# A change to a kernel

A Trainium2 kernel in raw Bass. Each change is traced through the code before it is run; then its result is given, and at the end why.

## The inputs

From the reference program:

~~~python
D_MODEL = 1024
BATCH = 1
SEQ = 512
DEPTH = 1
CHUNK = 64
Q_BLOCK = 128
A_HEADS = 8
A_HEAD_DIM = 64
A_WIDTH = A_HEADS * A_HEAD_DIM
B_HEADS = 8
B_Q_RANK = 256
B_KV_RANK = 128
B_NOPE = 64
B_ROPE = 32
B_V_DIM = 64
B_WIDTH = B_HEADS * B_V_DIM
ROPE_BASE = 10000.0
FFN_HIDDEN = 2816
NORM_EPS = 1e-6
NEG_INF = -1e30
IN_SIZES = (A_WIDTH, A_WIDTH, A_WIDTH, A_HEADS, B_Q_RANK, B_KV_RANK, B_ROPE, D_MODEL, D_MODEL)
IN_WIDTH = 3 * A_WIDTH + A_HEADS + B_Q_RANK + B_KV_RANK + B_ROPE + 2 * D_MODEL
NSA_HEADS = 16
NSA_KV_GROUPS = 2
NSA_HEADS_PER_GROUP = NSA_HEADS // NSA_KV_GROUPS
NSA_HEAD_DIM = 64
CMP_BLOCK = 32
CMP_STRIDE = 16
CMP_HIDDEN = 256
SLC_BLOCK = 64
SLC_TOPN = 16
WINDOW = 512
ROPE_THETA = 500000.0
ROPE_DIM = NSA_HEAD_DIM // 4
FORCED_SCORE = 1.0e4
RET_HEADS = 8
RET_KEY_DIM = 64
RET_VAL_DIM = 128
RET_CHUNK = 128
RET_ROPE_THETA = 10000.0
D_FF = 2816
EPS = 1e-6
GN_EPS = 1e-5
NEG_INF_2 = -1e30
NSA_Q_W = NSA_HEADS * NSA_HEAD_DIM
D_IN = sum(IN_WIDTHS)
def setup_inputs(seed=0):
    out = dict(first_inputs(seed))
    for name, value in second_inputs(seed + 1).items():
        if name != "x":
            out[name + "_2"] = value
    return out
def setup_inputs(seed=0):
    import zlib
    import numpy as np
    out = dict(_drawn_inputs(seed))
    spreads = {}
    factors = {'q_a_norm_g': 8.0,
     'kv_a_norm_g': 6.924,
     'b_gate': 8.0,
     'ffn1_norm_2': 5.867,
     'mix_norm_2': 4.389,
     'cmp_pos_emb_2': 52.201,
     'ret_gn_gain_2': 23.613,
     'ffn2_norm_2': 20.52,
     'final_norm_2': 22.416}
    for name, (base, spread) in spreads.items():
        noise = np.random.default_rng([zlib.crc32(name.encode()), seed]).standard_normal(out[name].shape)
        drawn = base * np.exp(spread * noise) if base else spread * noise
        out[name] = __import__('jax').numpy.asarray(drawn.astype(out[name].dtype))
    for name, factor in factors.items():
        out[name] = (out[name] * factor).astype(out[name].dtype)
    return out
~~~

## The kernel

This version passes the check below. Parts that the changes do not touch are left out, as marked.

~~~python
from contextlib import ExitStack
import numpy as np
import concourse.bass as bass
from concourse import mybir
P = 128
D = 1024
S = 512
KT = D // P
TB = S // P
FF = 2816
FT = FF // P
RING = 4
LOOKAHEAD = 2
CW = KT * P
EPS = 1e-6
GN_EPS = 1e-5
OFF = [P * (b * (b + 1) // 2) for b in range(TB + 1)]
# ... lines 18 to 52 left out
def build_program(nc, stream, xt, cols, tables, rows, decays, pos, w2, out):
    top = ExitStack()
    with top:
# ... lines 56 to 65 left out
        w_hi = sb("w_hi", [P, RING, CW], F32R, 8 * K)
        w_lo = sb("w_lo", [P, RING, CW], F32R, 24 * K)
        x = sb("x", [P, KT, S], F32, 40 * K)
        xn_hi = sb("xn_hi", [P, KT, S], F32R, 56 * K)
        xn_lo = sb("xn_lo", [P, KT, S], F32R, 72 * K)
# ... lines 71 to 88 left out
        banks = [top.enter_context(nc.psum_tensor(f"bank{b}", [P, S], F32)) for b in range(8)]
# ... lines 90 to 92 left out
        used = sem("chunks_used")
# ... lines 94 to 121 left out
        def mm3(to, a_hi, a_lo, b_hi, b_lo, start=True, stop=True):
            nc.tensor.matmul(to, a_hi, b_hi, start=start, stop=False, skip_group_check=True)
            nc.tensor.matmul(to, a_hi, b_lo, start=False, stop=False, skip_group_check=True)
            return nc.tensor.matmul(to, a_lo, b_hi, start=False, stop=stop, skip_group_check=True)
        def mm2(to, both, first, second, start=True, stop=True):
            nc.tensor.matmul(to, both, first, start=start, stop=False, skip_group_check=True)
            return nc.tensor.matmul(to, both, second, start=False, stop=stop, skip_group_check=True)
        def tile_chunk(slot, to, b_hi, b_lo, at=0, tiles=KT, normed=None):
# ... lines 130 to 143 left out
        def scaled_parts(gain):
            m, b = norm_sems, count_up(scaled=KT, hi=KT, lo=KT)
            def act_part(act):
# ... lines 147 to 149 left out
            def dve_part(dve):
                for k in range(KT):
                    if k >= 4:
                        dve.wait_ge(m["lo"], b["lo"] + k - 3)
                    nc.vector.scalar_tensor_tensor(squares[:, k % 4, :], x[:, k, :], col[:, gain + k:gain + k + 1],
                                                   norm_r[:], ALU.mult, ALU.mult).then_inc(m["scaled"], 1)
            def pool_part(pool):
# ... lines 157 to 178 left out
        def feed_forward(name, factor, gain, source_done, banks_free, joint=None, closing=None, summing=False):
# ... lines 180 to 189 left out
            def pe_part(pe):
# ... lines 191 to 280 left out
            def act_part(act):
# ... lines 282 to 305 left out
                def highs(t, i):
                    act.wait_ge(s["product"], 2 * i + (b + t + 3))
                    nc.scalar.activation(h_hi[:, bass.ds(i * 2 * S + t * S, S)], hid[:, t, :],
                                         ACT.Copy).then_inc(s["hi"], 1)
# ... lines 310 to 342 left out
            def dve_part(dve):
# ... lines 344 to 413 left out
            def pool_part(pool):
# ... lines 415 to 469 left out
        def score_bank(qb):
            return (banks[0][:, 0:P], banks[1][:, 0:2 * P], banks[0][:, P:S], banks[2][:])[qb]
        def at_least(eng, s, n, base=0):
            if n > 0:
                eng.wait_ge(s, n + base)
        att_sems = {k: sem(f"att_{k}") for k in ("staged_hi", "staged_lo", "v_hi", "v_lo", "scored", "biased", "negated",
                                                 "exp", "inverse", "scaled", "turned", "hi", "lo", "summed", "half",
                                                 "out", "cleared", "mask")}
        atts = dict.fromkeys(att_sems, 0)
# ... lines 479 to 508 left out
        def attention(q_raw, k_raw, v_raw, y_tile, scale, latent, fg):
            s, z = att_sems, dict(atts)
            for k, n in dict(staged_hi=16 if latent else 8, staged_lo=16 if latent else 8, v_hi=4, v_lo=4, scored=32,
                             biased=32, negated=8, exp=32, inverse=8, scaled=32, turned=32, hi=32, lo=32, summed=32, half=8, out=8,
                             cleared=8).items():
# ... lines 514 to 516 left out
            def score(pe, h):
                r = slice(0, P) if latent else slice(64 * (h % 2), 64 * (h % 2) + 64)
                pe.wait_ge(s["staged_lo"], 2 * (h + 1 if latent else h // 2 + 1) + z["staged_lo"])
                for place_of, qb in enumerate(SCORE_ORDER):
                    at_least(pe, s["biased"], 4 * (h - 1) + max(place_of, 1) + 1, z["biased"])
                    at, n = slice(qb * P, (qb + 1) * P), (qb + 1) * P
                    last = mm3(score_bank(qb), qs_hi[r, at], qs_lo[r, at], ks_hi[r, 0:n], ks_lo[r, 0:n], True, latent)
                    if not latent:
                        last = nc.tensor.matmul(score_bank(qb)[:, qb * P:n], ident_r[:], tri_r[:], start=False,
                                                stop=True, skip_group_check=True)
                    last.then_inc(s["scored"], 1)
            def units_pe(pe):
# ... lines 529 to 536 left out
                def values(h, kb):
                    if kb == 0:
                        at_least(pe, s["out"], h - 1, z["out"])
                        pe.wait_ge(s["v_lo"], h // 2 + 1 + z["v_lo"])
                    pe.wait_ge(s["lo"], 4 * h + kb + 1 + z["lo"])
                    at = slice(KOFF[kb], KOFF[kb + 1])
                    mm2(banks[6 + h % 2][:, kb * P:S], vs[:, kb, h % 2, :], pt_hi[:, at], pt_lo[:, at], kb == 0,
                        kb == TB - 1).then_inc(s["summed"], 1)
                def fill(slot, tiles):
                    for k in tiles:
                        w = slice(k * P, (k + 1) * P)
                        last = mm3(banks[3][:], w_hi[:, slot, w], w_lo[:, slot, w], xn_hi[:, k, :], xn_lo[:, k, :],
                                   k == 0, k == KT - 1)
                    return last
                for h in range(HEADS1):
# ... lines 552 to 558 left out
                    fill(slot, range(4, KT)).then_inc(used, 1)
# ... lines 560 to 563 left out
            def stage(act, h):
                tile = h if latent else h // 2
                at_least(act, s["scored"], 4 * h, z["scored"])
                nc.scalar.activation(qs_hi[:], q_raw[:, tile, :], ACT.Copy).then_inc(s["staged_hi"], 1)
                nc.scalar.activation(ks_hi[krows, :], k_raw[krows, tile, :], ACT.Copy).then_inc(s["staged_hi"], 1)
            def stage_low(pool, h):
                tile = h if latent else h // 2
                pool.wait_ge(s["staged_hi"], 2 * tile + 1 + z["staged_hi"])
                nc.gpsimd.tensor_tensor(qs_lo[:], q_raw[:, tile, :], qs_hi[:], ALU.subtract).then_inc(s["staged_lo"], 1)
                pool.wait_ge(s["staged_hi"], 2 * tile + 2 + z["staged_hi"])
                if latent:
                    pool.wait_ge(s["staged_lo"], 2 * tile + 1 + z["staged_lo"])
                nc.gpsimd.tensor_tensor(ks_lo[krows, :], k_raw[krows, tile, :], ks_hi[krows, :],
                                        ALU.subtract).then_inc(s["staged_lo"], 1)
                if latent:
                    pool.wait_ge(s["staged_lo"], 2 * tile + 2 + z["staged_lo"])
            def pair(i):
                return v_raw[:, :, i * P:(i + 1) * P].rearrange("p t (j d) -> p t j d", j=2)
            def stage_v(act, i):
                at_least(act, s["summed"], 8 * i, z["summed"])
                nc.scalar.activation(vs[:, :, :, 0:64], pair(i), ACT.Copy).then_inc(s["v_hi"], 1)
# ... lines 585 to 594 left out
            def output(act, h):
                act.wait_ge(s["summed"], 4 * h + 4 + z["summed"])
                r, other = halves(h % 2)
                nc.scalar.activation(y1[r, h // 2 + y_tile, :], banks[6 + h % 2][other, :], ACT.Copy).then_inc(s["half"], 1)
            def joined(dve, h):
                dve.wait_ge(s["half"], h + 1 + z["half"])
                r, to = halves(h % 2)[0], h // 2 + y_tile
                apart(dve)
                nc.vector.tensor_tensor(y1[r, to, :], y1[r, to, :], banks[6 + h % 2][r, :], ALU.add).then_inc(s["out"], 1)
            def units_act(act, between):
                def highs(h, blocks):
                    for kb in blocks:
                        act.wait_ge(s["turned"], 4 * h + kb + 1 + z["turned"])
                        at_least(act, s["summed"], 4 * (h - 1) + kb + 1, z["summed"])
                        nc.scalar.activation(pt_hi[:, KOFF[kb]:KOFF[kb + 1]], banks[4 + kb % 2][:, 0:S - kb * P],
                                             ACT.Copy).then_inc(s["hi"], 1)
                for h in range(HEADS1):
# ... lines 612 to 625 left out
                    act.wait_ge(s["cleared"], h + 1 + z["cleared"])
                    act.dma_start(g1_d[gate0 + h], gate_out[:, h % 2, :]).then_inc(g1_saved, 16)
                output(act, HEADS1 - 1)
            def biased(dve, h):
                for place_of, qb in enumerate(SCORE_ORDER):
                    dve.wait_ge(s["scored"], 4 * h + max(place_of, 1) + 1 + z["scored"])
# ... lines 632 to 637 left out
                    nc.vector.tensor_tensor_reduce(prob[:, h % 2, scores_rows(qb)], score_bank(qb), bias, 1.0, -3.0e38,
                                                   ALU.add, ALU.max, top_s[:, n:n + 1]).then_inc(s["biased"], 1)
                dve.wait_ge(s["biased"], 4 * h + 4 + z["biased"])
# ... lines 641 to 652 left out
            def units_dve(dve, between):
                for h in range(HEADS1):
# ... lines 655 to 669 left out
                    nc.vector.tensor_tensor(gate_out[:, h % 2, :], banks[3][:], norm_r[:], ALU.mult).then_inc(s["cleared"], 1)
# ... lines 671 to 682 left out
        def mixer1():
# ... lines 684 to 703 left out
            def pe_part(pe):
                pair_by_parts(pe, fq, (banks[0], banks[1]), xn_hi, xn_lo, (m["hi"], nb["hi"]), (m["low"], nb["low"]))
                for j in range(2, 8):
# ... lines 707 to 717 left out
                    last.then_inc(used, 1)
                pe.wait_ge(consts_in, 80)
                pe.wait_ge(consts_made, 2)
                for j in range(3):
                    slot = ready(pe, fc, j)
                    pe.wait_ge(a["qk"], j + 2)
                    tile_chunk(slot, banks[1 + j][:], xn_hi, xn_lo).then_inc(used, 1)
# ... lines 725 to 730 left out
                tile_chunk(slot, banks[0][:], xn_hi, xn_lo).then_inc(used, 1)
# ... lines 732 to 740 left out
                for j in range(4):
# ... lines 742 to 748 left out
                    last.then_inc(used, 1)
# ... lines 750 to 780 left out
                for j in range(4):
                    slot = ready(pe, fu, (0, 1, 2, 3)[j])
                    if j == 0:
                        pe.wait_ge(m["lo"], b["lo"] + 3)
                        pe.wait_ge(s["biased"], 32 + az["biased"])
                        pe.wait_ge(s["cleared"], 8 + az["cleared"])
                    if j in (0, 3):
                        for n in range(4):
# ... lines 789 to 791 left out
                            last.then_inc(a["ready"] if n < 3 else used, 1)
                    if j == 1:
                        for n in range(8):
# ... lines 795 to 804 left out
                            last.then_inc(a["ready"] if n < 7 else used, 1)
                    if j == 2:
                        for tb in range(TB):
# ... lines 808 to 811 left out
                            last.then_inc(a["ready"] if tb < 3 else used, 1)
# ... lines 813 to 819 left out
            def act_part(act):
# ... lines 821 to 860 left out
                nc.scalar.activation(lft_hi[:], banks[3][:, 0:32], ACT.Copy).then_inc(a["lft_hi"], 1)
# ... lines 862 to 869 left out
                def negated(h):
                    act.wait_ge(a["cum"], h + 1)
                    nc.scalar.activation(negc[:, h, :], banks[CUM_BANK[h]][:], ACT.Copy).then_inc(a["negc"], 1)
# ... lines 873 to 882 left out
                def between_a(act, h):
                    for k in ((0, 1) if h == 4 else (2,) if h == 5 else ()):
                        act.wait_ge(m["scaled"], b["scaled"] + k + 1)
                        nc.scalar.activation(c_hi[:, k, :], y1[:, 4 + k, :], ACT.Copy).then_inc(m["hi"], 1)
                    if h == 6:
                        act.wait_ge(s["scored"], 32 + az["scored"])
                        nc.scalar.activation(ks_hi[rotated, :], y1[rotated, 7, :], ACT.Copy).then_inc(a["sin"], 1)
# ... lines 890 to 892 left out
                def key(n):
                    made(act, 1, n, 8, 3)
                    nc.scalar.activation(mk[:, n, :], banks[(n + 4) % 8][:], ACT.Copy).then_inc(a["mk"], 1)
# ... lines 896 to 912 left out
                def highs_of_y(act, k):
                    act.wait_ge(s["staged_lo"], 2 * (k + 1) + bz["staged_lo"])
                    act.wait_ge(s["out"], (2 * k + 2 + az["out"]) if k < 4 else (2 * (k - 4) + 2 + bz["out"]))
                    nc.scalar.activation(y1_hi[:, k, :], y1[:, k, :], ACT.Copy).then_inc(merge_sems["y_hi"], 1)
                b_act(act, between_b)
                highs_of_y(act, 7)
            def dve_part(dve):
# ... lines 920 to 1035 left out
            def pool_part(pool):
# ... lines 1037 to 1096 left out
        def merged_out(pe, s, c0, fo, m_hi, m_lo, first_gated=0):
            slots = [ready(pe, fo, j) for j in range(2)]
            at_least(pe, s["gated"], first_gated, c0["gated"] + 4)
            for tiles in (range(KT - 1), range(KT - 1, KT)):
                for j in range(2):
# ... lines 1102 to 1108 left out
                    if KT - 1 in tiles:
                        last.then_inc(used, 1)
            for j in range(2, KT):
                slot = ready(pe, fo, j)
                pe.wait_ge(s["x"], j + 1 + c0["x"])
                tile_chunk(slot, banks[j % 4][:], m_hi, m_lo).then_inc(used, 1)
        def merge_one():
# ... lines 1116 to 1120 left out
            def pe_part(pe):
                pe.wait_ge(att_sems["biased"], atts["biased"])
                pe.wait_ge(att_sems["cleared"], atts["cleared"])
# ... lines 1124 to 1134 left out
                for T in range(2):
                    half(T, slots[T], 1).then_inc(used, 1)
                for T in range(2, KT):
                    slot = ready(pe, fm, T)
                    if T == 2:
                        pe.wait_ge(att_sems["lo"], atts["lo"])
                    if T == 3:
                        pe.wait_ge(att_sems["out"], atts["out"])
# ... lines 1143 to 1145 left out
                    half(T, slot, 1).then_inc(used, 1)
                merged_out(pe, s, c0, fo, m1_hi, m1_lo, 12)
            def act_part(act):
                act.wait_ge(g1_saved, 16 * 16)
                act.dma_start(x[:], xt.rearrange("p (k s) -> p k s", s=S)).then_inc(x_back, 16)
                def high_of_sum(T):
                    act.wait_ge(s["sum"], T + 1 + c0["sum"])
                    nc.scalar.activation(m1_hi[:, T, :], m1_temp(T, 0), ACT.Copy).then_inc(s["hi"], 1)
# ... lines 1154 to 1165 left out
            def dve_part(dve):
                dve.sem_inc(s["gated"], 4)
                for T in range(KT):
                    ahead(low_part, dve, fm, T)
                    dve.wait_ge(s["gate"], 2 * (T + 1) + c0["gate"])
                    finished(dve, fm, T)
                    for g in range(2):
                        nc.vector.tensor_tensor(m1_temp(T, g), m1_temp(T, g), banks[2 * (T % 4) + g][:], ALU.mult
                                                ).then_inc(s["gated"], 1)
                dve.sem_inc(s["x"], 4)
                dve.wait_ge(x_back, 16)
                for j in range(KT):
                    ahead(low_part, dve, fo, j)
                    finished(dve, fo, j)
                    nc.vector.tensor_tensor(x[:, j, :], x[:, j, :], banks[j % 4][:], ALU.add).then_inc(s["x"], 1)
            def pool_part(pool):
# ... lines 1182 to 1234 left out
        rq_hi = sb("rq_hi", [P, S], F32R, A0 + 48 * K)
        rq_lo = sb("rq_lo", [P, S], F32R, A0 + 50 * K)
        rk_hi = sb("rk_hi", [P, S], F32R, A0 + 52 * K)
        rk_lo = sb("rk_lo", [P, S], F32R, A0 + 54 * K)
# ... lines 1239 to 1241 left out
        gm_out = sb("gm_out", [P, 2, S], F32, A0 + 96 * K)
        weighted = sb("weighted", [P, OFF[TB]], F32, A0 + 101 * K)
# ... lines 1244 to 1254 left out
        def spill(name, dt, tiles=KT):
# ... lines 1256 to 1267 left out
        def mixer2(n_mix2, x_done):
# ... lines 1269 to 1288 left out
            def cmp_act(act):
# ... lines 1290 to 1293 left out
                for kv in range(2):
                    act.wait_ge(ck_copied, kv + 1)
                    for half in range(2):
                        r, other = (slice(64 * h, 64 * h + 64) for h in (half, 1 - half))
                        nc.scalar.activation(ck[r, 2 * kv + 1, :], ck[other, 2 * kv, :], ACT.Copy).then_inc(ck_crossed, 1)
# ... lines 1299 to 1312 left out
            def pe_part(pe):
                for j in range(2):
# ... lines 1315 to 1321 left out
                    last.then_inc(used, 1)
                slot = ready(pe, fg, 0)
                tile_chunk(slot, banks[3][:], xn_hi, xn_lo).then_inc(used, 1)
# ... lines 1325 to 1346 left out
                def kq_chunk(n):
# ... lines 1348 to 1352 left out
                    tile_chunk(slot, bank_of(n)[:], xn_hi, xn_lo).then_inc(used, 1)
                pe.wait_ge(*ck_done)
                for c in range(8):
# ... lines 1356 to 1379 left out
                    last.then_inc(used, 1)
# ... lines 1381 to 1384 left out
            def act_part(act):
# ... lines 1386 to 1397 left out
                for j in range(2):
                    ahead(high_part, act, fv, j)
                    act.wait_ge(t["blk"], 8 * (j + 1))
                    nc.scalar.activation(blk_parts[:, j, :, 0, :], blk[:, j], ACT.Copy).then_inc(t["hi"], 1)
# ... lines 1402 to 1427 left out
            def dve_part(dve):
# ... lines 1429 to 1484 left out
            def pool_part(pool):
# ... lines 1486 to 1520 left out
            prepare = (act_part, pe_part, dve_part, pool_part)
            return [cmp, prepare, nsa_out[:4]], nsa_out[4]
        def sparse_attention(start):
            s = {k: sem(f"nsa_{k}") for k in ("k_hi", "k_lo", "v_hi", "v_lo", "q_hi", "q_lo", "q_done", "guard",
                                              "c_scored", "c_dve", "c_exp", "c_turned", "c_hi", "c_lo", "zero",
                                              "cleared", "r_swapped", "r_sines", "r_done", "rv_turned", "rv_hi", "rv_lo")}
            s.update({k: att_sems[k] for k in ("scored", "biased", "negated", "exp", "inverse", "scaled", "turned", "hi", "lo",
                                               "summed", "half", "out")})
            z = atts
            fn = FIRST["b2_nsa"]
            UNITS = 32
            units = [(0, 0), (0, 1), (1, 0), (1, 1)]
            def summed_by(unit):
                return 18 * (unit // 4) + (5, 9, 14, 18)[unit % 4]
            lower, upper = slice(0, 64), slice(64, P)
# ... lines 1536 to 1542 stand in the diff
                def score(U):
                    j, m = units[U % 4]
                    if U % 16 < 2:
                        pe.wait_ge(s["k_lo"], k_ready(U // 16, m))
                    if U % 4 == 0:
                        pe.wait_ge(s["q_done"], 2 * (U // 4 + 1))
                    for n, qb in enumerate(SCORE_ORDER):
                        at_least(pe, s["biased"], 4 * (U - 1) + max(n, 1) + 1, z["biased"])
                        at = slice(qb * P, (qb + 1) * P)
                        mm2(score_bank(qb), nq[:, j, at], nk_a[:, m, 0:(qb + 1) * P], nk_b[:, m, 0:(qb + 1) * P]
                            ).then_inc(s["scored"], 1)
                def turn(U, kb):
                    at_least(pe, s["lo"], 4 * U + kb - 1, z["lo"])
# ... lines 1556 to 1561 left out
                def values(U, kb):
                    m = units[U % 4][1]
                    pe.wait_ge(s["lo"], 4 * U + kb + 1 + z["lo"])
                    at = slice(KOFF[kb], KOFF[kb + 1])
                    mm2(banks[6][:, kb * P:S], nvs[:, kb, m, :], npt_hi[:, at], npt_lo[:, at], False,
                        m == 1 and kb == TB - 1).then_inc(s["summed"], 1)
                def compressed_scores(i):
                    pe.wait_ge(s["q_done"], 2 * i + 2)
                    pe.wait_ge(s["k_lo"], k_ready(i // 4, "kc"))
                    at_least(pe, s["rv_lo"], i)
# ... lines 1572 to 1577 left out
                def compressed_turn(i, j):
                    if j == 0:
                        pe.wait_ge(s["c_dve"], 10 * i + 10)
                    at_least(pe, s["c_lo"], 2 * i + j)
# ... lines 1582 to 1585 left out
                def compressed_values(i, j):
# ... lines 1587 to 1589 left out
                    at_least(pe, s["out"], 2 * i + j, z["out"])
                    mm2(banks[6][:], vcs[:], cpt_hi[:], cpt_lo[:], True, False).then_inc(s["summed"], 1)
                def retained_values(i):
                    pe.wait_ge(s["cleared"], 4 * i + 1)
# ... lines 1594 to 1599 left out
                def fill(slot, tiles):
                    for k in tiles:
                        w = slice(k * P, (k + 1) * P)
                        last = mm3(banks[3][:], w_hi[:, slot, w], w_lo[:, slot, w], xn_hi[:, k, :], xn_lo[:, k, :],
                                   k == 0, k == KT - 1)
                    return last
                compressed_scores(0)
                score(0)
                score(1)
                pe.wait_ge(q["out"], 14)
                for U in range(UNITS):
# ... lines 1611 to 1618 left out
                    at_least(pe, s["cleared"], U)
                    fill(slot, range(0, 4))
                    turn(U, 2)
                    turn(U, 3)
                    fill(slot, range(4, KT)).then_inc(used, 1)
                    if u == 0:
                        compressed_turn(i, 0)
                    if u == 2 and i < 7:
# ... lines 1627 to 1632 stand in the diff
                        values(U, kb)
                retain[1](pe)
            def high_k(g):
                for m in range(2):
                    k = nqk[:, g + 8 + 2 * m, :]
                    nc.scalar.activation(nk_a[lower, m, :], k[lower], ACT.Copy).then_inc(s["k_hi"], 1)
                    nc.scalar.activation(nk_b[upper, m, :], k[upper], ACT.Copy).then_inc(s["k_hi"], 1)
            def high_kc(g):
                k = kc_raw[:, g * 32:(g + 1) * 32]
                nc.scalar.activation(kc_a[lower, :], k[lower], ACT.Copy).then_inc(s["k_hi"], 1)
                nc.scalar.activation(kc_b[upper, :], k[upper], ACT.Copy).then_inc(s["k_hi"], 1)
            def high_v(g):
                for m in range(2):
                    nc.scalar.activation(nvs[:, :, m, 0:64], nv[:, :, g * 64 + 128 * m:g * 64 + 128 * m + 64], ACT.Copy
                                         ).then_inc(s["v_hi"], 1)
            def high_vc(g):
                nc.scalar.activation(vcs[:, 0:64], vc_raw[:, g, 0:64], ACT.Copy).then_inc(s["v_hi"], 1)
            def high_q(i):
                for j in range(2):
                    r = halves(j)[0]
                    nc.scalar.activation(nq[r, j, :], nqk[r, i, :], ACT.Copy).then_inc(s["q_hi"], 1)
            def cross_q(act, i):
                for j in range(2):
                    r, other = halves(j)
                    act.wait_ge(s["q_lo"], 2 * i + j + 1)
                    nc.scalar.activation(nq[other, j, :], q_low[r, :], ACT.Copy).then_inc(s["q_done"], 1)
            def low_q(pool, i):
                if i == 0:
                    pool.wait_ge(x_saved, 16)
                at_least(pool, s["q_done"], 2 * i)
# ... lines 1663 to 1667 left out
            def low_k(pool, g, base):
                for m in range(2):
                    k = nqk[:, g + 8 + 2 * m, :]
                    for n, (r, to, hi) in enumerate(((lower, nk_b, nk_a), (upper, nk_a, nk_b))):
# ... lines 1672 to 1674 left out
            def low_kc(pool, g, base):
                k = kc_raw[:, g * 32:(g + 1) * 32]
                for n, (r, to, hi) in enumerate(((lower, kc_b, kc_a), (upper, kc_a, kc_b))):
# ... lines 1678 to 1690 left out
            def act_part(act):
# ... lines 1692 to 1713 left out
                def highs(U, blocks):
                    for kb in blocks:
                        act.wait_ge(s["turned"], 4 * U + kb + 1 + z["turned"])
                        if U:
                            act.wait_ge(s["summed"], summed_by(U - 1) - 3 + kb + z["summed"])
                        nc.scalar.activation(npt_hi[:, KOFF[kb]:KOFF[kb + 1]],
                                             banks[4 + kb % 2][:, 0:S - kb * P], ACT.Copy).then_inc(s["hi"], 1)
                def compressed_high(i, j):
                    act.wait_ge(s["c_turned"], 2 * i + j + 1)
                    at_least(act, s["summed"], 18 * i + (1 if j else -8), z["summed"])
                    nc.scalar.activation(cpt_hi[:], banks[7][:], ACT.Copy).then_inc(s["c_hi"], 1)
                def retained_high(i):
                    act.wait_ge(s["rv_turned"], i + 1)
                    at_least(act, rv_saved, 32 * i)
                    nc.scalar.activation(rv_hi_out[:], banks[7][:], ACT.Copy).then_inc(s["rv_hi"], 1)
                def output(i, j):
                    act.wait_ge(s["summed"], summed_by(4 * i + 2 * j + 1) + z["summed"])
                    r, other = halves(j)
                    nc.scalar.activation(a_raw[r, i, :], banks[6][other, :], ACT.Copy).then_inc(s["half"], 1)
                def save(U):
# ... lines 1734 to 1737 left out
                    if saved:
                        at_least(act, saved, 16 * i)
                    apart(act)
                    nc.scalar.activation(to[:], banks[3][:], function).then_inc(s["cleared"], 1)
                    if saved:
                        act.wait_ge(s["cleared"], U + 1)
# ... lines 1744 to 1748 left out
                for U in range(UNITS):
                    i, u = U // 4, U % 4
                    highs(U, (0, 1))
# ... lines 1752 to 1761 left out
                    if U + 1 < UNITS:
                        exps(U + 1, (0, 1, 2))
                    highs(U, (2, 3))
                    if u == 2 and i < 7:
                        cross_q(act, i + 1)
                    if U + 1 < UNITS:
# ... lines 1768 to 1781 left out
                        act.dma_start(rv_hi_d[i], rv_hi_out[:].bitcast(F32)).then_inc(rv_saved, 16)
                        act.wait_ge(s["rv_lo"], i + 1)
                        act.dma_start(rv_lo_d[i], rv_lo_out[:].bitcast(F32)).then_inc(rv_saved, 16)
                    if U == 30:
# ... lines 1786 to 1792 stand in the diff
                dve.wait_ge(t["gates"], 1)
                def biased(U):
                    for place_of, qb in enumerate(SCORE_ORDER):
                        dve.wait_ge(s["scored"], 4 * U + max(place_of, 1) + 1 + z["scored"])
                        if place_of == 0:
                            at_least(dve, s["turned"], 4 * (U - 1), z["turned"])
# ... lines 1799 to 1801 left out
                        nc.vector.tensor_tensor_reduce(nprob[:, U % 2, scores_rows(qb)], score_bank(qb),
                                                       bias_tri[:, S - width:S], 1.0, -3.0e38, ALU.add, ALU.max,
                                                       top_s[:, n:n + 1]).then_inc(s["biased"], 1)
                    dve.wait_ge(s["biased"], 4 * U + 4 + z["biased"])
# ... lines 1806 to 1829 left out
                def joined(i, j):
                    dve.wait_ge(s["half"], 2 * i + j + 1 + z["half"])
                    r = halves(j)[0]
                    apart(dve)
                    nc.vector.tensor_tensor(a_raw[r, i, :], a_raw[r, i, :], banks[6][r, :], ALU.add).then_inc(s["out"], 1)
# ... lines 1835 to 1868 left out
                def rotate(i):
                    finished(dve, fn, 4 * i + 1)
                    at_least(dve, s["r_done"], i)
                    apart(dve)
                    nc.vector.stream_shuffle(r_swap[:], banks[3][:], SWAP16).then_inc(s["r_swapped"], 1)
                    nc.vector.tensor_tensor(r_qk[:, i, :], banks[3][:], ret_c[:], ALU.mult).then_inc(s["cleared"], 1)
                compressed_shift(0)
                biased(0)
                scaled(0)
                for U in range(UNITS):
# ... lines 1879 to 1881 left out
                    if U + 1 < UNITS:
                        biased(U + 1)
                    lows(U, (0, 1))
                    if u == 0:
                        compressed_scale(i)
                        if i:
                            joined(i - 1, 1)
# ... lines 1889 to 1895 left out
                    if u == 2:
                        joined(i, 0)
                    if U + 1 < UNITS:
                        scaled(U + 1)
# ... lines 1900 to 1907 stand in the diff
                    if i < 7:
                        low_q(pool, i + 1)
                    if i == 3:
                        low_kc(pool, 1, 6)
                        low_k(pool, 1, 8)
                    if i == 7:
                        first_pool(pool)
                    pool.wait_ge(s["r_swapped"], i + 1)
                    nc.gpsimd.tensor_tensor(r_swap[:], r_swap[:], ret_s[:], ALU.mult).then_inc(s["r_sines"], 1)
                    pool.wait_ge(s["cleared"], 4 * i + 2)
# ... lines 1918 to 1923 left out
                retain[3](pool)
            staged = (high_q, high_k, high_kc, high_v, high_vc, low_q, low_k, low_kc, low_v, low_vc, centring, cross_q)
            return act_part, pe_part, dve_part, pool_part, retain[4], staged
        def retention(nsa):
            s = {k: sem(f"ret_{k}") for k in ("staged_hi", "staged_lo", "scored", "weighted", "hi", "lo", "summed",
                                              "out", "square", "var", "root", "recip", "done", "gated", "cleared")}
            decay_in, rv_in = ([sem(f"ret_{n}_in{k}") for k in range(2)] for n in ("decay", "rv"))
            gr_in, r_low = sem("ret_gr_in"), sem("b2_r_low")
            y = merge_sems
            y0 = merges["y"]
# ... lines 1934 to 1939 stand in the diff
                return (banks[0][:], banks[1][:, 0:384], banks[2][:, 0:256], banks[1][:, 384:S])[kb]
            def high_qk(act, pair):
                at_least(act, s["scored"], 8 * pair)
                act.wait_ge(nsa["r_done"], 5 + pair)
                nc.scalar.activation(rq_hi[:], r_qk[:, pair, :], ACT.Copy).then_inc(s["staged_hi"], 1)
                nc.scalar.activation(rk_hi[:], r_qk[:, 4 + pair, :], ACT.Copy).then_inc(s["staged_hi"], 1)
            def low_qk(pool, pair):
                for n, (to, hi) in enumerate(((rq_lo, rq_hi), (rk_lo, rk_hi))):
                    pool.wait_ge(s["staged_hi"], 2 * pair + n + 1)
                    nc.gpsimd.tensor_tensor(to[:], r_qk[:, 4 * n + pair, :], hi[:], ALU.subtract).then_inc(s["staged_lo"], 1)
            def decay_to(pool, h):
                if h < 2:
                    pool.wait_ge(nsa["v_hi"], 6)
                    pool.wait_ge(nsa["v_lo"], 6)
                else:
                    pool.wait_ge(s["weighted"], 4 * (h - 1))
                pool.dma_start(decay[:, h % 2, :], decays[h]).then_inc(decay_in[h % 2], 16)
            def first_act(act):
                high_qk(act, 0)
            def first_pool(pool):
# ... lines 1960 to 1973 stand in the diff
                    for n, kb in enumerate(ORDER_K):
                        pe.wait_ge(s["lo"], 4 * h + n + 1)
# ... lines 1976 to 2006 stand in the diff
                    for n, kb in enumerate(ORDER_K):
                        act.wait_ge(s["weighted"], 4 * h + n + 1)
                        at_least(act, s["summed"], 4 * (h - 1) + n + 1)
                        nc.scalar.activation(ws_hi[:, KOFF[kb]:KOFF[kb + 1]], weighted[:, KOFF[kb]:KOFF[kb + 1]],
                                             ACT.Copy).then_inc(s["hi"], 1)
                def rooted(h):
                    act.wait_ge(s["var"], h + 1)
                    at_least(act, s["done"], h)
                    nc.scalar.activation(gn_r[:], banks[5][:], ACT.Sqrt, bias=col[:, COLS["gneps"]:COLS["gneps"] + 1],
                                         scale=1.0 / P).then_inc(s["root"], 1)
                def values_in(pair):
                    if pair < 2:
                        act.wait_ge(nsa["summed"], 144 + atts["summed"])
                    else:
                        act.wait_ge(s["summed"], 8 * (pair - 1))
                    for to, dram in ((rv_hi, rv_hi_d), (rv_lo, rv_lo_d)):
                        act.dma_start(to[:, pair % 2].bitcast(F32), dram[2 * pair:2 * pair + 2].rearrange("h p s -> p h s")
                                      ).then_inc(rv_in[pair % 2], 16)
                def high_out(act, k):
# ... lines 2026 to 2036 stand in the diff
                    elif h % 2 == 0 and h < 6:
                        values_in(h // 2 + 1)
                    if h % 2 == 0 and h < 6:
                        high_qk(act, h // 2 + 1)
                    if h + 1 < HEADS:
                        highs(h + 1)
                    ahead(high_part, act, fgm, h)
                    if h:
                        rooted(h - 1)
                    act.wait_ge(s["summed"], 4 * h + 4)
                    nc.scalar.activation(r_raw[:, h, :], banks[6 + h % 2][:], ACT.Copy).then_inc(s["out"], 1)
                    at_least(act, s["var"], h)
# ... lines 2049 to 2054 stand in the diff
                        for k in R_FIRST:
                            high_out(act, k)
# ... lines 2057 to 2063 stand in the diff
                for j in range(2):
# ... lines 2065 to 2071 stand in the diff
                def weigh(h):
                    dve.wait_ge(decay_in[h % 2], 16 * (h // 2 + 1))
                    for n, kb in enumerate(ORDER_K):
                        dve.wait_ge(s["scored"], 4 * h + (1, 3, 3, 4)[n])
                        at_least(dve, s["lo"], 4 * (h - 1) + n + 1)
                        nc.vector.tensor_tensor(weighted[:, KOFF[kb]:KOFF[kb + 1]], score_bank(kb),
                                                decay[:, h % 2, 0:S - kb * P], ALU.mult).then_inc(s["weighted"], 1)
                def normalise(h):
                    dve.wait_ge(s["root"], h + 1)
                    nc.vector.reciprocal(gn_r[:], gn_r[:]).then_inc(s["recip"], 1)
                    dve.wait_ge(s["recip"], h + 1)
                    dve.wait_ge(s["out"], h + 1)
                    at = COLS["ret"] + h
                    nc.vector.scalar_tensor_tensor(r_raw[:, h, :], r_raw[:, h, :], col[:, at:at + 1], gn_r[:], ALU.mult,
                                                   ALU.mult).then_inc(s["done"], 1)
                    dve.wait_ge(gr_in, 16)
                    dve.wait_ge(s["done"], h + 1)
# ... lines 2089 to 2094 stand in the diff
                    ahead(low_part, dve, fgm, h)
                    if h:
                        normalise(h - 1)
                for k in R_FIRST:
                    low_out(k)
                normalise(HEADS - 1)
                for j in range(2):
                    ahead(low_part, dve, fm, j)
                for k in range(len(R_FIRST), HEADS):
                    low_out(k)
            def pool_part(pool):
                def lows(h):
                    for n, kb in enumerate(ORDER_K):
                        pool.wait_ge(s["hi"], 4 * h + n + 1)
                        nc.gpsimd.tensor_tensor(ws_lo[:, KOFF[kb]:KOFF[kb + 1]], weighted[:, KOFF[kb]:KOFF[kb + 1]],
                                                ws_hi[:, KOFF[kb]:KOFF[kb + 1]], ALU.subtract).then_inc(s["lo"], 1)
                lows(0)
                for h in range(HEADS):
# ... lines 2113 to 2115 left out
                        decay_to(pool, h + 2)
                    if h + 1 < HEADS:
                        lows(h + 1)
                    for k in A_TILES.get(h, ()):
# ... lines 2120 to 2126 stand in the diff
                slots.append(ready(pe, first, j))
                for k in range(KT):
                    if j == 0:
                        pe.wait_ge(high[0], high[1] + k + 1)
                    w = slice(k * P, (k + 1) * P)
                    nc.tensor.matmul(to[j][:], w_hi[:, slots[j], w], b_hi[:, k, :], start=k == 0, stop=False,
                                     skip_group_check=True)
                    nc.tensor.matmul(to[j][:], w_lo[:, slots[j], w], b_hi[:, k, :], start=False, stop=False,
                                     skip_group_check=True)
            for j in range(2):
                for k in range(KT):
                    if j == 0:
                        pe.wait_ge(low[0], low[1] + k + 1)
                    last = nc.tensor.matmul(to[j][:], w_hi[:, slots[j], k * P:(k + 1) * P], b_lo[:, k, :], start=False,
                                            stop=k == KT - 1, skip_group_check=True)
                last.then_inc(used, 1)
        def merge_two(ret, r_low):
# ... lines 2144 to 2149 left out
                merges[k] += n
            def tile_of(n):
                return 2 * (n // 4) + n % 2, n // 2 % 2
            def summands(T):
# ... lines 2154 to 2162 stand in the diff
                    slot = ready(pe, fm, n)
                    if T >= 4:
                        pe.wait_ge(s["gated"], n - 8 + 1 + 4 + c0["gated"])
                    tile_chunk(slot, banks[BANKS[T % 4][branch]][:], *((a_hi, a_lo), (r_hi, r_lo))[branch]).then_inc(used, 1)
                merged_out(pe, s, c0, fo, m2_hi, m2_lo, 12)
            def act_part(act):
                act.dma_start(x[:], x_d.rearrange("p (k s) -> p k s", s=S)).then_inc(x_back, 16)
                def high_of_sum(T):
                    act.wait_ge(s["sum"], T + 1 + c0["sum"])
                    nc.scalar.activation(m2_hi[:, T, :], m2_temps[:, T, 0, :], ACT.Copy).then_inc(s["hi"], 1)
                for n in range(N):
                    T, branch = tile_of(n)
# ... lines 2175 to 2177 left out
                    nc.scalar.activation(m2_temps[:, T, branch, :], m2_temps[:, T, branch, :], ACT.Sigmoid
# ... lines 2179 to 2186 left out
            def dve_part(dve):
                dve.sem_inc(s["gated"], 4)
                for n in range(N):
                    T, branch = tile_of(n)
                    if n >= 2:
                        ahead(low_part, dve, fm, n)
                    dve.wait_ge(s["gate"], n + 1 + c0["gate"])
                    finished(dve, fm, n)
                    nc.vector.tensor_tensor(m2_temps[:, T, branch, :], m2_temps[:, T, branch, :],
                                            banks[BANKS[T % 4][branch]][:], ALU.mult).then_inc(s["gated"], 1)
                dve.sem_inc(s["x"], 4)
                dve.wait_ge(x_back, 16 + 16)
                for j in range(KT):
                    ahead(low_part, dve, fo, j)
                    finished(dve, fo, j)
                    nc.vector.tensor_tensor(x[:, j, :], x[:, j, :], banks[j % 4][:], ALU.add).then_inc(s["x"], 1)
            def pool_part(pool):
# ... lines 2204 to 2235 left out
        def _(sp):
            sp.dma_start(col[:], cols[:, P:2 * P]).then_inc(col_in, 16)
            for piece in range(4):
                if piece % 2 == 0:
                    sp.dma_start(w_raw[:, piece // 2, :], stream[piece // 2]).then_inc(loaded[piece // 2], 16)
                tiles = slice(2 * piece, 2 * piece + 2)
                sp.dma_start(x[:, tiles], xt.rearrange("p (k s) -> p k s", s=S)[:, tiles]).then_inc(x_in[piece], 16)
# ... lines 2243 to 2264 left out
        def _(pe):
            pe.sem_inc(used, RING)
# ... lines 2267 to 2335 left out
def pack_second(a):
# ... lines 2337 to 2341 left out
    nsa = np.stack([_tiles(rv), np.concatenate([_tiles(rq[:, order]), _tiles(rk[:, order])]), _tiles(ga), _tiles(rg)], 1)
    merge = np.stack([_tiles(a[f"w_branch_{n}_2"][0]).reshape(4, 2, P, CW) for n in ("nsa", "ret")], 1)
# ... lines 2344 to 2351 left out
def second_tables():
# ... lines 2353 to 2360 left out
    nsa = (f16[row % 8], np.where(row < 8, -1.0, 1.0), row < 16)
    ret = (f64[(row // 32) * 16 + row % 16], np.where(row % 32 < 16, -1.0, 1.0), row < 64)
# ... lines 2363 to 2394 left out
~~~

## The check

Each version is built for the chip and then run in the instruction-level simulator with its race detector on. The run must end, and the outputs must be finite and agree with the reference within bounds. A version can fail by a data race, a semaphore race, a deadlock, NaN or inf, wrong values, a read of memory that it has not written, or a refusal by the build. The simulator fills memory that was never written with NaN and refuses most reads of bytes that still belong to an earlier tile.

## Change 1, to the kernel above

~~~diff
--- before.py
+++ after.py
@@ -1536,7 +1536,7 @@
             def k_ready(g, part):
                 return 6 if g == 0 else {"kc": 8, 0: 10, 1: 12}[part]
             t, q, k_twice = start
-            first_act, first_pool, retain = retention(s)
+            first_act, first_pool, first_pe, retain = retention(s)
             def pe_part(pe):
                 pe.wait_ge(s["zero"], 1)
                 pe.wait_ge(q["out"], 12)
@@ -1627,6 +1627,9 @@
                         compressed_scores(i + 1)
                     if U + 2 < UNITS:
                         score(U + 2)
+                    if U == UNITS - 1:
+                        pe.wait_ge(s["biased"], 4 * UNITS + z["biased"])
+                        first_pe(pe)
                     if u % 2 == 0:
                         compressed_values(i, u // 2)
                     for kb in range(TB):
@@ -1786,7 +1789,6 @@
                         act.wait_ge(s["k_lo"], 12)
                         first_act(act)
                 output(7, 1)
-                act.wait_ge(s["out"], 16 + z["out"])
                 retain[0](act)
             def dve_part(dve):
                 dve.wait_ge(t["pad"], 1)
@@ -1900,8 +1902,7 @@
                     ahead(low_part, dve, fn, U)
                     if u == 1:
                         rotate(i)
-                joined(7, 1)
-                retain[2](dve)
+                retain[2](dve, joined)
             def pool_part(pool):
                 pool.wait_ge(q["done"], 12)
                 for i in range(8):
@@ -1934,6 +1935,7 @@
             fgm, fm = FIRST["b2_gm"], FIRST["b2_merge"]
             HEADS = 8
             R_FIRST = range(3)
+            nsa_outs = atts["out"]
             A_TILES = {5: range(0, 3), 6: range(3, 6), 7: range(6, 8)}
             ORDER_K = (0, 1, 3, 2)
             def score_bank(kb):
@@ -1960,14 +1962,16 @@
                 low_qk(pool, 0)
                 decay_to(pool, 0)
                 decay_to(pool, 1)
+            def score(pe, h):
+                r = slice(64 * (h % 2), 64 * (h % 2) + 64)
+                pe.wait_ge(s["staged_lo"], 2 * (h // 2 + 1))
+                for n, kb in enumerate(ORDER_K):
+                    at_least(pe, s["weighted"], 4 * (h - 1) + (1, 3, 3, 4)[n])
+                    mm3(score_bank(kb), rk_hi[r, kb * P:(kb + 1) * P], rk_lo[r, kb * P:(kb + 1) * P],
+                        rq_hi[r, kb * P:S], rq_lo[r, kb * P:S]).then_inc(s["scored"], 1)
+            def first_pe(pe):
+                score(pe, 0)
             def pe_part(pe):
-                def score(h):
-                    r = slice(64 * (h % 2), 64 * (h % 2) + 64)
-                    pe.wait_ge(s["staged_lo"], 2 * (h // 2 + 1))
-                    for n, kb in enumerate(ORDER_K):
-                        at_least(pe, s["weighted"], 4 * (h - 1) + (1, 3, 3, 4)[n])
-                        mm3(score_bank(kb), rk_hi[r, kb * P:(kb + 1) * P], rk_lo[r, kb * P:(kb + 1) * P],
-                            rq_hi[r, kb * P:S], rq_lo[r, kb * P:S]).then_inc(s["scored"], 1)
                 def values(h):
                     at_least(pe, s["square"], h - 1)
                     pe.wait_ge(rv_in[h // 2 % 2], 32 * (h // 4 + 1))
@@ -1976,31 +1980,33 @@
                         w, at = slice(kb * P, (kb + 1) * P), slice(KOFF[kb], KOFF[kb + 1])
                         mm3(banks[6 + h % 2][:, kb * P:S], rv_hi[:, h // 2 % 2, h % 2, w], rv_lo[:, h // 2 % 2, h % 2, w],
                             ws_hi[:, at], ws_lo[:, at], n == 0, n == TB - 1).then_inc(s["summed"], 1)
-                def fill(slot, tiles):
+                def fill(h, slot, tiles):
                     for k in tiles:
                         w = slice(k * P, (k + 1) * P)
-                        last = mm3(banks[3][:], w_hi[:, slot, w], w_lo[:, slot, w], xn_hi[:, k, :], xn_lo[:, k, :],
+                        last = mm3(banks[3 + h % 2][:], w_hi[:, slot, w], w_lo[:, slot, w], xn_hi[:, k, :], xn_lo[:, k, :],
                                    k == 0, k == KT - 1)
                     return last
                 def squares_summed(h):
                     pe.wait_ge(s["square"], h + 1)
                     at_least(pe, s["root"], h)
                     nc.tensor.matmul(banks[5][:], ones[:], gn_sq[:], start=True, stop=True).then_inc(s["var"], 1)
-                score(0)
                 for h in range(HEADS):
                     if 0 < h < HEADS - 1:
-                        score(h + 1)
+                        score(pe, h + 1)
                     if h:
                         squares_summed(h - 1)
                     slot = ready(pe, fgm, h)
                     if h == 0:
                         pe.wait_ge(nsa["cleared"], 32)
-                    at_least(pe, s["cleared"], h)
-                    fill(slot, range(0, 4))
+                    at_least(pe, s["cleared"], h - 1)
+                    fill(h, slot, range(0, 4))
+                    if h:
+                        values(h)
+                    fill(h, slot, range(4, KT)).then_inc(used, 1)
                     if h == 0:
-                        score(1)
-                    values(h)
-                    fill(slot, range(4, KT)).then_inc(used, 1)
+                        score(pe, 1)
+                        pe.wait_ge(nsa["out"], 16 + nsa_outs)
+                        values(0)
                 squares_summed(HEADS - 1)
             def act_part(act):
                 def highs(h):
@@ -2026,11 +2032,11 @@
                     act.wait_ge(s["gated"], k + 1)
                     nc.scalar.activation(r_hi[:, k, :], r_raw[:, k, :], ACT.Copy).then_inc(y["y_hi"], 1)
                 act.wait_ge(rv_saved, 32 * HEADS)
+                values_in(0)
+                highs(0)
                 act.wait_ge(gr_saved, 16 * HEADS)
                 act.wait_ge(ga_saved, 16 * HEADS)
-                values_in(0)
                 act.dma_start(gr_silu[:], gr_d.rearrange("k p s -> p k s")).then_inc(gr_in, 16)
-                highs(0)
                 for h in range(HEADS):
                     if h == 0:
                         values_in(1)
@@ -2049,6 +2055,7 @@
                     nc.scalar.activation(gn_sq[:], banks[6 + h % 2][:], ACT.Square).then_inc(s["square"], 1)
                     for k in A_TILES.get(h, ()):
                         act.wait_ge(s["staged_lo"], 8)
+                        act.wait_ge(nsa["out"], 16 + nsa_outs)
                         nc.scalar.activation(a_hi[:, k, :], a_raw[:, k, :], ACT.Copy).then_inc(y["y_hi"], 1)
                     if h == HEADS - 1:
                         act.wait_ge(s["weighted"], 4 * HEADS)
@@ -2057,7 +2064,7 @@
                     finished(act, fgm, h)
                     at_least(act, gm_saved, 16 * h)
                     apart(act)
-                    nc.scalar.activation(gm_out[:, h % 2, :], banks[3][:], ACT.Copy).then_inc(s["cleared"], 1)
+                    nc.scalar.activation(gm_out[:, h % 2, :], banks[3 + h % 2][:], ACT.Copy).then_inc(s["cleared"], 1)
                     act.wait_ge(s["cleared"], h + 1)
                     act.dma_start(gm_d[h], gm_out[:, h % 2, :]).then_inc(gm_saved, 16)
                 rooted(HEADS - 1)
@@ -2065,7 +2072,7 @@
                     ahead(high_part, act, fm, j)
                 for k in range(len(R_FIRST), HEADS):
                     high_out(act, k)
-            def dve_part(dve):
+            def dve_part(dve, joined):
                 def low_out(k):
                     dve.wait_ge(y["y_hi"], y0 + KT + k + 1)
                     nc.vector.tensor_tensor(r_lo[:, k, :], r_raw[:, k, :], r_hi[:, k, :], ALU.subtract).then_inc(r_low, 1)
@@ -2089,6 +2096,7 @@
                     nc.vector.tensor_tensor(r_raw[:, h, :], r_raw[:, h, :], gr_silu[:, h, :], ALU.mult
                                             ).then_inc(s["gated"], 1)
                 weigh(0)
+                joined(7, 1)
                 for h in range(HEADS):
                     if h + 1 < HEADS:
                         weigh(h + 1)
@@ -2120,7 +2128,7 @@
                         pool.wait_ge(y["y_hi"], y0 + k + 1)
                         nc.gpsimd.tensor_tensor(a_lo[:, k, :], a_raw[:, k, :], a_hi[:, k, :],
                                                 ALU.subtract).then_inc(y["y_lo"], 1)
-            return first_act, first_pool, (act_part, pe_part, dve_part, pool_part, (s, r_low))
+            return first_act, first_pool, first_pe, (act_part, pe_part, dve_part, pool_part, (s, r_low))
         def pair_by_parts(pe, first, to, b_hi, b_lo, high, low):
             slots = []
             for j in range(2):
@@ -2154,9 +2162,10 @@
                 return 4 * (T // 2) + 3 + T % 2 + 4 + c0["gated"]
             def pe_part(pe):
                 for branch, (y_hi, y_lo) in enumerate(((a_hi, a_lo), (r_hi, r_lo))):
+                    if branch:
+                        pe.wait_ge(ret["cleared"], KT)
                     pair_by_parts(pe, fm + 2 * branch, [banks[BANKS[t][branch]] for t in range(2)], y_hi, y_lo,
                                   (s["y_hi"], c0["y"] + KT * branch), ((s["y_lo"], c0["y"]), (r_low, 0))[branch])
-                pe.wait_ge(ret["cleared"], KT)
                 pe.wait_ge(ret["root"], KT)
                 for n in range(4, N):
                     T, branch = tile_of(n)
~~~

### Trace

1. Hunks in order.
- 1536: `retention(s)` now also returns `first_pe`.
- 1627: at U = 31 the PE waits `biased` 4*UNITS, then runs retention's head-0 score into banks 0, 1, 2, ahead of values(31).
- 1786 and 1900: Scalar loses `wait_ge(s["out"], 16 + z["out"])`. `joined(7, 1)` moves into retention's Vector part.
- 1934: `nsa_outs = atts["out"]`.
- 1960 to 1976: `score` takes `pe`. `fill` writes `banks[3 + h % 2]`, the `cleared` wait is h-1, and the h = 0 order becomes fill, score(1), `out` wait, values(0).
- 2026 to 2057: `values_in(0)` and `highs(0)` come before the `gr_silu` load, the a_hi copies wait `nsa["out"]`, and gm_out reads `banks[3 + h % 2]`.
- 2065 to 2089: `weigh(0)`, then `joined(7, 1)`.
- 2120: return tuple. 2154: the `ret["cleared"]` KT wait moves ahead of branch 1.

2. Names. `return first_act, first_pool, first_pe, (...)` matches the four-name unpack. `retain[2](dve, joined)` matches `def dve_part(dve, joined)`, and `retain[4]` is still `(s, r_low)`. `retention(s)` runs after `s.update` with the shared semaphores, so `nsa["out"]` exists. `z = atts` is the same object that `nsa_outs` samples, so 16 + nsa_outs equals the removed constant as long as `atts` stays unchanged between the call and emission. The existing `values_in` reads `atts["summed"]` at emission with target 144, so it needs the same.

3. Early score, banks 0 to 2. Do NSA readers remain? `pe.wait_ge(s["biased"], 4 * UNITS + z["biased"])` waits for all 128 Vector reductions out of the NSA score banks. The compressed scores' bank is in omitted lines, but `compressed_turn(7, 0)` waited `c_dve` 80 at U = 28, which is all eight groups of ten. No later `score(U + 2)` follows, since 33 is not below 32. Values(31) then write only bank 6. The banks are free.

4. Can that score block for ever? It needs `staged_lo` 2. Scalar runs `first_act` at U = 30, needing `r_done` 5 and `k_lo` 12. Pool runs `first_pool` at i = 7, before its `r_swapped` 8 wait. Scalar's U = 30 work needs, among others, values(29) through `summed_by(U - 1)`, biased(31) from a score issued at PE trip 29, and fill 30. Pool's staging waits `staged_hi` 1 and 2. `r_done` 5 comes from Pool trip i = 4. None of these needs values(31), so there is no cycle.

5. Score waits at h = 0: 4*(-1) + (1,3,3,4) gives -3,-1,-1,0, so `at_least` emits nothing. At h = 1 they are 1, 3, 3, 4. Blocks kb 1 and kb 3 share bank 1: weigh waits `scored` 3 before reading kb 1, so the PE has left the bank, and score(1) waits `weighted` 3 before rewriting it. The `first_mm` of kb 3 clears bits of a finished group, which leaves its data intact.

6. Weigh(0) now runs on Vector before all NSA values are known to be finished. It reads decay, gated by `decay_in`, and writes `weighted` at A0 + 101K, 1280*4 = 5120 bytes. The old order had `joined(7, 1)` first, which implied `half` 16 and hence values(31) done. Could `weighted` overlay something values(31) still reads, such as npt_hi, npt_lo or nvs? Their addresses are in omitted lines. If it overlays nprob, turn(31, 0..3) precede `first_pe` on the PE, and the Trainium skill's TensorE page says matmuls complete in program order, so `scored` covers those reads. The values operands stay an open risk, with no printed overlap.

7. Bank 6. NSA's values(31) is read by Scalar `output(7, 1)` and Vector `joined(7, 1)`. Retention values(0) rewrites it after `pe.wait_ge(nsa["out"], 16 + nsa_outs)`. `joined` waits `half` 16 before reading, and `out` rises on its completion. Ordered. Values(1) writes bank 7 after `rv_in[0]` 32, whose loads Scalar issues after `rv_saved` 256. That covers the NSA bank-7 copies into rv_hi_out and rv_lo_out.

8. Scalar without its `out` wait. `output(7, 1)` already waits all NSA sums, and `values_in(0)` waits 144. `highs(0)` writes ws_hi after `weighted`, and `lo` 128 stands behind those sums, so the PE, Vector and Scalar uses of npt are over. `joined` touches only a_raw and bank 6. a_raw is read by Scalar from h = 5, after the new `out` wait, and Pool reads it behind `y_hi`. r_raw[0] is written after retention `summed` 4, which follows the PE's `out` wait. The removed cover is replaced where joined's bytes are concerned.

9. Fill banks. h = 0: bank 3 after nsa `cleared` 32. h = 1: bank 4, `cleared` 0, no wait. Are old turned(31, 2) readers finished? values(31, 3) waited `lo` 128, whose lows follow the `hi` copies, so both readers of bank 4 are done. h = 2: bank 3, `cleared` 1. h = 7: bank 4, `cleared` 6, so head 5's copy has left. Scalar reads bank 3 + h % 2 after `finished(act, fgm, h)`. squares_summed keeps bank 5, values keep 6 and 7. No same-bank pair.

10. Queue progress at h = 0 and 1. PE: fill(0), whose chunk was prepared by the NSA lookahead of 2, then score(1) after `weighted` 4, then `out` 16. Vector: weigh(0) needs the early score, `joined` needs `half` 16, which follows values(31); the PE reaches those right after `first_pe`. Then weigh(1) needs score(1) and `lo` 1 to 4, from Pool lows(0) after Scalar highs(0). Scalar h = 0: `high_qk(1)` waits `scored` 8, highs(1) waits `weighted` 8, then `summed` 4. PE values(0) needs `lo` 4. At h = 1 score(2) needs `staged_lo` 4 and `weighted` 8, squares_summed(0) needs `square` 1, and values(1) needs `lo` 8. Every producer stands earlier.

11. Middle h = 4: score(5) waits `weighted` 20, values(4) waits `square` 3, fill waits `cleared` 3. Last h = 7: no score, values(7) waits `square` 6, then squares_summed(7) waits `square` 8. Scalar's `rooted(h - 1)` waits a `var` that the PE gives before values(h). `normalise` waits `gr_in`, whose load is issued before Scalar's loop. Closed.

12. Merge. a_hi tiles 6 and 7 are made at h = 7 before Scalar's eighth `cleared`, so branch 0 can run while bank 4 still holds head 7's gate. Safe only if `BANKS[0][0]` and `BANKS[1][0]` are not 4. BANKS is in omitted lines. Branch 1 waits `cleared` 8, and other tiles follow it. Bank 3, head 6's, was not in branch 0's pair in a race-free order, since the old wait came after both pairs. Bank 7's square was awaited by squares_summed(7). The moved wait needs only Scalar's h = 7 copy, so it cannot block.

13. Weighing. No printed line shows a fault. The riskiest new access is weigh(0)'s write to `weighted` while values(31) may run, and its address neighbours are unprinted. Next is branch 0's bank pair against bank 4. The early score itself is closed by the `biased` 4*UNITS wait, and bank 6 by `nsa["out"]`. The forecast is a pass, with a data race as the leading alternative.

Verdict before the run: it passes the check (chance of passing: 69 in 100).

### Result

The version passed the check.

## Why change 1 passed

A near version failed with a data race:

~~~text
PsumBankConflict: PSUM bank conflict (core 0): PE WRITE(bank6) and the earlier DVE READ(bank6) both use PSUM bank 6, partitions 64-95, and nothing orders them: the earlier instruction is DVE instruction #1676 and engine PE is only synchronized with DVE instructions through #1675.
Prior Instruction I-14705 : DVE TensorTensor out=[dt.float32@a_raw_124_set+265728:[[4096, 64], [1, 512]]] in=[dt.float32@a_raw_124_set+265728:[[4096, 64], [1, 512]], dt.float32@bank6_set+32768:[[512, 64], [1, 512]]] op=AluOpType.add  update:S[att_out]++1
[cut]
~~~

From that version to this one:

~~~diff
--- before.py
+++ after.py
@@ -2006,4 +2006,5 @@
                     if h == 0:
                         score(pe, 1)
+                        pe.wait_ge(nsa["out"], 16 + nsa_outs)
                         values(0)
                 squares_summed(HEADS - 1)
~~~

The change moves `joined(7, 1)` behind `weigh(0)` on Vector and removes Scalar's `act.wait_ge(s["out"], 16 + z["out"])`. That wait had kept the last read of NSA's bank 6 ahead of Scalar's `highs(0)`, and so ahead of retention's `values(0)`; retention's first staging and its first score were never behind it.

Retention's `values(0)` writes `banks[6 + h % 2]`, bank 6. Its other waits reach too short. `lo` 4 follows Pool's lows, Scalar's `highs(0)` and `weighted` 4, so it proves Vector only through the last multiply of `weigh(0)`. Scalar's own bank-6 read, `output(7, 1)`, is covered because it stands before `highs(0)`. Vector's add in `joined` is not.

`pe.wait_ge(nsa["out"], 16 + nsa_outs)` before `values(0)` waits for that add's increment.

The near version lacks only this line. Its message names a Vector add into `a_raw` that reads bank 6 and updates `att_out`, with the PE synchronized only through #1675 while the add is #1676. This fits `weigh(0)` ending just before `joined(7, 1)`. The message does not name the head of the PE write, but it is `values(0)`: the added line stands directly before it, and the next write to bank 6, `values(2)`, waits for `lo` 12, which follows Vector work behind the add.

The rule comes from the message and the Trainium skill's PSUM page: two engines must not use one bank and quadrant unordered.

On a chip. No chip run of this version is shown, and a pass in the simulator leaves that open.

The trace in hindsight. The forecast was right. Step 7 decided it: it ties retention's rewrite of bank 6 to `nsa["out"]` and to the completion of `joined`. Steps 6 and 12 rested on left-out lines, the overlays of `weighted` and the table `BANKS`; step 3 on the unseen bank of the compressed scores, step 4 on the unseen `r_done` increment, step 9 on the unseen lows. The pass settles these doubts for the checker only. Step 13 ranked `weigh(0)` and the merge banks as riskiest and called bank 6 closed; bank 6 is the place where the near version failed.

To carry over. When a last PSUM read is moved behind work of the next phase on the same engine, check that the next writer of that bank waits on that read's own increment or on that of a compute instruction behind it on its engine, since a wait reached through the earlier work stops short of the read.
